# A change to a kernel

A Trainium2 kernel in raw Bass. Each change is traced through the code before it is run; then its result is given, and at the end why.

## The inputs

From the reference program:

~~~python
D_MODEL = 1024
BATCH = 1
SEQ = 512
DEPTH = 2
HEAD_DIM = 64
ROT_DIM = HEAD_DIM // 4
ROPE_THETA = 500000.0
A_GROUPS = ((128, 1), (512, 4), (2048, 16))
A_HEADS = 8
B_HEADS = D_MODEL // (2 * HEAD_DIM)
D_FF = ((8 * D_MODEL // 3 + 255) // 256) * 256
CONV_WIDTH = 3
Q_BLOCK = 128
N_A_LAYERS = DEPTH // 2
N_B_LAYERS = DEPTH - N_A_LAYERS
NORM_EPS = 1e-6
SUBLN_EPS = 1e-5
NEG_INF = -1e30
kernel_name = "yoco_dilated_diffattn_convffn_block"
~~~

The reference program's inputs, by name, type and shape:

~~~text
x: float32 [1, 512, 1024]
c: float32 [1, 1024]
positions: int32 [1, 512]
mod_mix_w: float32 [2, 1024, 3072]
mod_mix_b: float32 [2, 3072]
mod_ffn_w: float32 [2, 1024, 3072]
mod_ffn_b: float32 [2, 3072]
norm_pre_mix: float32 [2, 1024]
norm_post_mix: float32 [2, 1024]
norm_pre_ffn: float32 [2, 1024]
norm_post_ffn: float32 [2, 1024]
ffn_w_gate: float32 [2, 1024, 2816]
ffn_w_up: float32 [2, 1024, 2816]
ffn_conv_w: float32 [2, 3, 2816]
ffn_conv_b: float32 [2, 2816]
ffn_w_down: float32 [2, 2816, 1024]
a_w_qkv: float32 [1, 1024, 4608]
a_w_o: float32 [1, 512, 1024]
kv_norm: float32 [1024]
kv_mod_w: float32 [1024, 2048]
kv_mod_b: float32 [2048]
b_w_k: float32 [1024, 1024]
b_w_v: float32 [1024, 1024]
b_w_q: float32 [1, 1024, 1024]
b_lambda_q1: float32 [1, 64]
b_lambda_k1: float32 [1, 64]
b_lambda_q2: float32 [1, 64]
b_lambda_k2: float32 [1, 64]
b_subln: float32 [1, 128]
b_w_o: float32 [1, 1024, 1024]
~~~

## The kernel

This version passes the check below. Parts that the changes do not touch are left out, as marked.

~~~python
import math
from contextlib import ExitStack
import numpy as np
import concourse.bass as bass
from concourse import mybir
F32 = mybir.dt.float32
F32R = mybir.dt.float32r
BF16 = mybir.dt.bfloat16
I32 = mybir.dt.int32
ALU = mybir.AluOpType
ACT = mybir.ActivationFunctionType
AX = mybir.AxisListType
# ... lines 13 to 27 left out
        self.stream, self.k, self.step, self.before = stream, k, step, before
# ... lines 29 to 39 left out
    def done(self, sig, ahead=0):
        return self._number(sig, ahead, 1)
    def here(self, sig, ahead=0):
        event = self.n.get(sig.stream, 0) + ahead
        return sig.sems[event % sig.k], sig.step
    def at(self, stream, k):
        assert self.turn is None or self.per.get(stream, 0) % k == 0, (stream, k)
        return self.n.get(stream, 0) % k
    def passed(self, stream, events=1):
        self.n[stream] = self.n.get(stream, 0) + events
# ... lines 50 to 71 left out
def yoco_trunk(nc, x, c, positions, mod_mix_w, mod_mix_b, mod_ffn_w, mod_ffn_b,
# ... lines 73 to 76 left out
    _, T, D = x.shape
    FF = ffn_w_gate.shape[2]
    DT = D // P
    FT = FF // P
    NT = T // P
    A_INNER = a_w_o.shape[1]
    PAIRS = A_INNER // P
# ... lines 84 to 89 left out
    assert (T, D, NT) == (512, 1024, CLASSES) and FT == 22 and PAIRS == 4 and HEADS_B == 8
# ... lines 91 to 95 left out
    with ExitStack() as ctx:
# ... lines 97 to 99 left out
        raw = sb("raw", [P, 3, 1024])
        whi = sb("whi", [P, 3, 1024], F32R)
        wlo = sb("wlo", [P, 3, 1024], F32R)
# ... lines 103 to 146 left out
        with l0_mem:
# ... lines 148 to 153 left out
            oA = sb("oA", [P, PAIRS, NT, P], F32, l0_mem)
            masks = sb("masks", [P, (6 * CLASSES + 2) * P], BF16, l0_mem)
        with ExitStack() as o_mem:
            sb("o_before", [P, 2 * DT, T], F32, o_mem)
            ohi = sb("ohi", [P, PAIRS, T], F32R, o_mem)
            olo = sb("olo", [P, PAIRS, T], F32R, o_mem)
# ... lines 160 to 219 left out
        def out_of_class(pair, p):
            if (pair, p) == (PAIRS - 1, CLASSES - 1):
# ... lines 222 to 228 left out
        hi_ready = signal("hi_ready", "chunk")
        lo_ready = signal("lo_ready", "chunk")
# ... lines 231 to 323 left out
        V_HALVES = (0, 0, 1, 1, 1, 1, 2, 2, 1, 1, 2, 0)
# ... lines 325 to 328 left out
        CHUNKS_A = 3 * DT // 2 + 6 * PAIRS + 2 + PAIRS
# ... lines 330 to 336 left out
        def row_of_b(k, slots):
            if k < 3:
                return whi[:, slots[k], :], wlo[:, slots[k], :]
# ... lines 340 to 343 left out
        def value_cols(g):
            return (PAIRS if g == 0 else PAIRS - 1) * P
# ... lines 346 to 357 left out
        def _(sp):
            at = Count(sp)
            def load(src, cols=P):
                sp.wait_ge(*at.done(lo_ready, -3))
                k = src.shape[1]
                dst = raw[:, at.at("chunk", 3), 0:k * cols].rearrange("p (k n) -> p k n", n=cols)
                sp.dma_start(dst, src).then_inc(*at.here(w_landed))
                at.passed("chunk")
            def load_rows(w, kt):
                for k in range(kt):
                    sp.wait_ge(*at.done(lo_ready, -3))
                    sp.dma_start(raw[:, at.at("chunk", 3), :], w[k * P:(k + 1) * P, :]).then_inc(*at.here(w_landed))
# ... lines 370 to 377 left out
            def load_values(g, n):
                sp.wait_ge(*at.done(lo_ready, -3))
                first, cols = (g * 3 + 2) * A_INNER, value_cols(g)
                src = a_w_qkv[0][2 * n * P:(2 * n + 2) * P, first:first + cols]
                sp.dma_start(raw[:, at.at("chunk", 3), 0:2 * cols].rearrange("p (k n) -> p k n", n=cols),
                             src.rearrange("(k p) n -> p k n", p=P)).then_inc(*at.here(w_landed))
                at.passed("chunk")
            def load_last_values(c):
                sp.wait_ge(*at.done(lo_ready, -3))
                for g in (1, 2):
                    first = (g * 3 + 2) * A_INNER + (PAIRS - 1) * P
                    src = a_w_qkv[0][4 * c * P:(4 * c + 4) * P, first:first + P].rearrange("(k p) n -> p k n", p=P)
                    dst = raw[:, at.at("chunk", 3), :].rearrange("p (k g n) -> p k g n", k=4, g=2)[:, :, g - 1, :]
# ... lines 391 to 409 left out
            for pair in range(1, PAIRS):
# ... lines 411 to 413 left out
            load_rows(a_w_o[0], PAIRS)
# ... lines 415 to 448 left out
        def _(pe):
            at = Count(pe)
            def product(out_, w, rhs_hi, rhs_lo, first, last):
                slot, cols = w
                pe.matmul(out_, whi[:, slot, cols], rhs_hi, start=first, stop=False)
                pe.matmul(out_, whi[:, slot, cols], rhs_lo, start=False, stop=False)
                return pe.matmul(out_, wlo[:, slot, cols], rhs_hi, start=False, stop=last)
            def project(rhs, k0, k1, ksteps=DT, first=True, last=True, stride=P, col0=0, done=True, open_=True):
                bank = acc[at.at("bank", 3)]
                slot = at.at("chunk", 3)
                if open_:
                    if first:
                        pe.wait_ge(*at.done(acc_free, -3))
                    pe.wait_ge(*at.done(lo_ready))
                for k in range(k0, k1):
                    mm = product(bank[:], (slot, slice(k * stride + col0, k * stride + col0 + P)), rhs[0](k), rhs[1](k),
# ... lines 465 to 470 left out
            def keep_warm(n, bank=None):
                for _ in range(n):
# ... lines 473 to 499 left out
            def token_products(hi, lo, slot, t, k, first, last):
                return row_products(hi, lo, whi[:, slot, :], wlo[:, slot, :], t, k, first, last)
# ... lines 502 to 507 left out
            def enter(h, buffers):
# ... lines 509 to 514 left out
                for half in range(2):
                    cols = slice(2 * P * half, 2 * P * half + 2 * P)
                    for b in range(3):
                        if half == 0:
                            pe.wait_ge(*at.done(lo_ready, b))
# ... lines 520 to 547 left out
            def token_stage(hi, lo, kt, diags=None, gated=False, norms=True, turn_last=None, lead=1):
                def operands(k, b=0):
                    if gated:
                        pe.wait_ge(*at.done(g_ready, k))
                    pe.wait_ge(*at.done(lo_ready, b))
# ... lines 553 to 621 left out
            def values_chunk(g, c, between=None):
                pe.wait_ge(*at.done(lo_ready))
                slot = at.at("chunk", 3)
                if g == 0 and c in (0, 2):
                    for k in (2 * c, 2 * c + 1):
                        pe.wait_ge(*at.done(h_ready, k))
                        w = slice(k % 2 * value_cols(g), (k % 2 + 1) * value_cols(g))
                        for t in range(NT):
                            for n, (a, b) in enumerate(((hhi, whi), (hhi, wlo), (hlo, whi))):
                                mm = pe.matmul(ps[:, t, 0:value_cols(g)], a[:, k, tile_cols(t)], b[:, slot, w], start=(k == 0 and n == 0), stop=False)
# ... lines 632 to 636 left out
                for t in range(NT):
# ... lines 638 to 643 left out
                    for k in (2 * c, 2 * c + 1):
                        w = slice(k % 2 * value_cols(g), (k % 2 + 1) * value_cols(g))
                        for n, (a, b) in enumerate(((hhi, whi), (hhi, wlo), (hlo, whi))):
                            mm = pe.matmul(ps[:, t, 0:value_cols(g)], a[:, k, tile_cols(t)], b[:, slot, w], start=(k == 0 and n == 0), stop=(k == DT - 1 and n == 2))
# ... lines 648 to 680 left out
            def part(half):
                h = tiles(hhi, hlo)
                bank = ps[:, at.at("abank", 2), :]
                slot = at.at("chunk", 3)
                if half == 0:
                    pe.wait_ge(*at.done(pair_free, -2))
                    pe.wait_ge(*at.done(lo_ready))
                for k in range(half * DT // 2, (half + 1) * DT // 2):
                    mm = product(bank, (slot, slice(k * P, (k + 1) * P)), h[0](k), h[1](k), k == 0, k == DT - 1)
# ... lines 690 to 699 left out
            def values(pair, p, back, ahead=0):
# ... lines 701 to 704 left out
                if pair == PAIRS - 1:
                    pe.wait_ge(*at.done(v_out, p - NT))
                if (pair, p) == (PAIRS - 1, CLASSES - 1):
# ... lines 708 to 716 left out
            def attend_pair(proj, pair):
# ... lines 718 to 749 left out
                def last_values(p, ks=range(DT)):
                    if p:
                        pe.wait_ge(*at.done(v_out, p - 1 - NT))
                    else:
                        pe.wait_ge(*at.done(lo_ready, ks[0] // 4))
                        pe.wait_ge(*at.done(lo_ready, ks[-1] // 4))
                    for k in ks:
                        slot = (at.n["chunk"] + k // 4) % 3
                        w = slice(k % 4 * 2 * P, (k % 4 + 1) * 2 * P)
                        for n, (a, b) in enumerate(((hhi, whi), (hhi, wlo), (hlo, whi))):
                            mm = pe.matmul(ps[:, 0, 0:2 * P], a[:, k, tile_cols(p)], b[:, slot, w], start=(k == 0 and n == 0), stop=(k == DT - 1 and n == 2))
# ... lines 761 to 767 left out
                def lead_of_a(t, k):
                    pe.wait_ge(*at.done(lo_ready, k))
# ... lines 770 to 843 left out
            for pair in range(PAIRS):
                attend_pair(pair < PAIRS - 1, pair)
            def output_of_a():
                slots = [(at.n["chunk"] + k) % 3 for k in range(PAIRS)]
                def products(t, k):
                    if k == PAIRS - 1:
                        return row_products(ohi, olo, last_row_hi, last_row_lo, t, k, False, True)
                    return token_products(ohi, olo, slots[k], t, k, k == 0, False)
                pe.wait_ge(*at.done(o_split, PAIRS))
                pe.wait_ge(*at.done(lo_ready, 3))
# ... lines 854 to 858 left out
                for k in range(PAIRS):
# ... lines 860 to 862 left out
                for k in range(PAIRS):
                    if k == PAIRS - 2:
# ... lines 865 to 867 left out
                at.passed("ojob", PAIRS + 1)
                at.passed("chunk", PAIRS)
# ... lines 870 to 895 left out
            def values_b(g, c, ts):
                slot = at.at("chunk", 3) if g or c == 3 else (at.n["chunk"] + c) % 3
                for t in ts:
                    if g and c == 0:
                        pe.wait_ge(*at.done(v_out, t - NT))
                    for k in (2 * c, 2 * c + 1):
                        w = slice(k % 2 * T, k % 2 * T + T)
                        for n, (a, b) in enumerate(((khi, whi), (khi, wlo), (klo, whi))):
                            mm = pe.matmul(ps[:, V_BANKS[t], :], a[:, k, tile_cols(t)], b[:, slot, w], start=(k == 0 and n == 0), stop=(k == DT - 1 and n == 2))
# ... lines 905 to 908 left out
            def part_of_b(kind, half):
                hi, lo = (khi, klo) if kind else (hhi, hlo)
                bank = ps[:, at.at("abank", 2), :]
                slot = at.at("chunk", 3)
                if half == 0:
                    pe.wait_ge(*at.done(pair_free, -2))
                    pe.wait_ge(*at.done(lo_ready))
                for k in range(half * DT // 2, (half + 1) * DT // 2):
                    mm = product(bank, (slot, slice(k * P, (k + 1) * P)), hi[:, k, :], lo[:, k, :], k == 0, k == DT - 1)
# ... lines 918 to 921 left out
            def enter_b():
                for c in range(3):
                    pe.wait_ge(*at.done(lo_ready, c))
# ... lines 925 to 943 left out
                pe.wait_ge(*at.done(lo_ready))
# ... lines 945 to 957 left out
                for c in range(DT // 2):
                    pe.wait_ge(*at.done(lo_ready))
# ... lines 960 to 1011 left out
            def lead_of_b(t, half, ks):
                slots = [(at.n["chunk"] + k) % 3 for k in range(3)]
                for k in ks:
                    pe.wait_ge(*at.done(lo_ready, k))
# ... lines 1016 to 1057 left out
            def output_of_b():
# ... lines 1059 to 1073 left out
                pe.wait_ge(*at.done(lo_ready, 7))
# ... lines 1075 to 1093 left out
        def _(act):
            at = Count(act)
            def split_last_row_of_a():
                slot = (at.n.get("chunk", 0) + 2) % 3
                act.wait_ge(*at.done(w_landed, 2))
                act.activation(last_row_hi[:], raw[:, slot, :], ACT.Copy).then_inc(*at.here(hi_ready, 2))
            def split_head(ahead=2, values_too=False, used=None):
                slot = (at.n.get("chunk", 0) + ahead) % 3
# ... lines 1102 to 1106 left out
                act.activation(whi[:, slot, :], raw[:, slot, :], ACT.Copy).then_inc(*at.here(hi_ready, ahead))
# ... lines 1108 to 1118 left out
            def token_stage(kt, buffers, norms, split_ahead=0, rows_apart=False):
# ... lines 1120 to 1173 left out
                else:
# ... lines 1175 to 1178 left out
                    if rows_apart:
                        scale_and_round(0, norms[0], 0)
                        square_y(2)
                        for _ in range(3):
# ... lines 1183 to 1310 left out
            def attend_pair(proj, pair):
# ... lines 1312 to 1324 left out
                last = pair == PAIRS - 2
# ... lines 1326 to 1351 left out
                else:
# ... lines 1353 to 1359 left out
                    def last_values(p):
                        act.wait_ge(*(at.done(v_ready) if p < NT - 1 else at.done(chunk_used, 1)))
                        act.activation(vA[:, 1:3, p, (PAIRS - 1) * P:PAIRS * P], ps[:, 0, 0:2 * P].rearrange("p (g n) -> p g n", g=2),
# ... lines 1363 to 1411 left out
            for pair in range(PAIRS):
                attend_pair(pair < PAIRS - 1, pair)
            token_stage(PAIRS, buffers_a, [(hhi, 1, FFN[0])], split_ahead=1)
# ... lines 1415 to 1494 left out
            def split_row(k):
                at.passed("chunk")
                slot = (at.n["chunk"] + 2) % 3
                act.wait_ge(*at.done(w_landed, 2))
                act.activation(row_of_b(k, ())[0], raw[:, slot, :], ACT.Copy).then_inc(*at.here(hi_ready, 2))
# ... lines 1500 to 1552 left out
        def _(dve):
# ... lines 1554 to 1558 left out
            def split_rest(ahead=2):
                slot = (at.n.get("chunk", 0) + ahead) % 3
                dve.wait_ge(*at.done(hi_ready, ahead))
                head = whi[:, slot, :].bitcast(F32)
                dve.tensor_tensor(wlo[:, slot, :], raw[:, slot, :], head, ALU.subtract).then_inc(*at.here(lo_ready, ahead))
# ... lines 1564 to 1576 left out
            def split_last_row_of_a():
                slot = (at.n.get("chunk", 0) + 2) % 3
                dve.wait_ge(*at.done(hi_ready, 2))
                dve.tensor_tensor(last_row_lo[:], raw[:, slot, :], last_row_hi[:].bitcast(F32),
                                  ALU.subtract).then_inc(*at.here(lo_ready, 2))
            def token_stage(kt, buffers, norms, late=None, split_ahead=0, rows_apart=False):
                u, full = buffers
                for k in range(split_ahead, kt - 3):
                    at.passed("chunk")
                    split_rest()
# ... lines 1587 to 1589 left out
                def split_next():
                    at.passed("chunk")
                    split_rest()
# ... lines 1593 to 1627 left out
                def rest(pair, norm, nth, half, order):
# ... lines 1629 to 1632 left out
                    dve.tensor_tensor(lo[:, ks, cols], full[:, nth % 2, ks, :], hi[:, ks, cols].bitcast(F32),
                                      ALU.subtract).then_inc(*at.here(n_ready if half else n_half, order))
# ... lines 1635 to 1642 left out
                else:
# ... lines 1644 to 1667 left out
                    elif len(norms) > 1:
# ... lines 1669 to 1674 left out
                        dve.wait_ge(*at.done(lo_ready, 2))
# ... lines 1676 to 1697 left out
                    else:
# ... lines 1699 to 1704 left out
                        dve.wait_ge(*at.done(lo_ready, 2))
# ... lines 1706 to 1724 left out
            def mod_half(sums, pair, half):
                sum_ = sums[:, 2 * pair:2 * pair + 2, :].rearrange("p a n -> p (a n)")
                slot = at.at("mod", 2)
                dve.wait_ge(*at.done(m_landed))
                for k in range(DT // 2):
                    src, factor = mraw[:, slot, k, :], csil[:, half * DT // 2 + k:half * DT // 2 + k + 1]
# ... lines 1731 to 1773 left out
            chain(dve.tensor_tensor(lams[0:1, 5:6], lams[0:1, 3:4], lams[0:1, 2:3], ALU.subtract))
# ... lines 1775 to 1838 left out
            def h_rest(k, whole):
# ... lines 1840 to 1846 left out
                dve.tensor_tensor(hlo[:, k, :], tmp[:, k % 3, :], hhi[:, k, :].bitcast(F32), ALU.subtract).then_inc(*at.here(h_ready, k))
            start_chain((0, 1), 0, 0, scale_last_tokens)
            start_chain((2, 3), 4, 1)
            split_rest(0)
# ... lines 1851 to 1853 left out
            split_rest(1)
# ... lines 1855 to 1858 left out
            split_rest(2)
# ... lines 1860 to 1862 left out
                h_rest(k, False)
            at.passed("chunk")
            split_rest()
            at.passed("h", DT)
            dve.wait_ge(*at.done(sines_ready, 1))
            chain(dve.tensor_scalar(sinT[:], sinT[:], small[:, RSIGN:RSIGN + 1], None, ALU.mult))
            dve.tensor_scalar(cosT[:], cosT[:], small[:, RMASK:RMASK + 1], small[:, RKEEP:RKEEP + 1], ALU.mult, ALU.add).then_inc(*at.here(tables_ready))
            dve.wait_ge(*at.done(tables_ready))
            partner = [(i + ROT_HALF) % (2 * ROT_HALF) if i < 2 * ROT_HALF else i for i in range(32)]
            def rope(dst, bank, free, ahead=0):
                part, whole = tmp[:, 0, :], tmp[:, 1, :]
                dve.wait_ge(*at.done(chunk_used, ahead))
                dve.wait_ge(*at.done(roped, -1))
                dve.tensor_tensor(whole, bank, cosT[:], ALU.mult)
                dve.stream_shuffle(part, bank, partner).then_inc(*at.here(free))
                dve.wait_ge(*at.done(free))
                chain(dve.tensor_tensor(part, part, sinT[:], ALU.mult))
                dve.tensor_tensor(dst, part, whole, ALU.add).then_inc(*at.here(roped))
                at.passed("rope")
            def rest_of_qk(s):
                g, kind = KINDS[s]
                dve.wait_ge(*at.done(qk_heads))
                if kind:
                    ins = dve.tensor_tensor(klo0[:, g, :], qkB[:, 2 * g + 1, :], khi0[:, g, :].bitcast(F32), ALU.subtract)
                else:
                    ins = dve.scalar_tensor_tensor(qlo[:, g, :], qkB[:, 2 * g, :], SCORE_SCALE, qhi[:, g, :].bitcast(F32),
                                                   ALU.mult, ALU.subtract)
                ins.then_inc(*at.here(qk_rests))
                at.passed("gsplit")
            halves_done = [0]
            def mod_halves(n):
                for _ in range(n):
                    pair, half = divmod(halves_done[0], 2)
                    mod_half(macc, pair % 4, half)
                    halves_done[0] += 1
            def pair_columns(first, n):
                mod_columns(mod_column(first), 2 * n)
            def rope_chunk(s):
                g, kind = KINDS[s]
                rope(qkB[:, 2 * g + kind, :], ps[:, at.at("abank", 2), :], pair_free)
                at.passed("abank")
            def rest_of_chunk():
                at.passed("chunk")
                split_rest()
            def values_chunk(step):
                rest_of_chunk()
                mod_halves(V_HALVES[step])
                if step in (7, 10):
                    pair_columns(0 if step == 7 else 2, 2)
            for step in range(1, 4):
                values_chunk(step)
            def first_pair():
                for s in range(6):
                    g, kind = KINDS[s]
                    rope_chunk(s)
                    rest_of_chunk()
                    rest_of_qk(s)
                dve.wait_ge(*at.done(masks_laid))
            def attend_pair(proj, pair):
                def maxima(p):
                    dve.wait_ge(*at.done(ps_ready, p))
                    for hh in range(2):
                        dve.tensor_tensor_reduce(head_prob(p, hh, proj), head_scores(hh), head_mask(p, hh), -1.0, 3e38,
                                                 ALU.add, ALU.min, nmax[:, hh, p % 2:p % 2 + 1]).then_inc(*at.here(maxed, 2 * p + hh))
                def normalise(p, hh):
                    dve.wait_ge(*at.done(exped, 2 * p + hh))
                    chain(dve.reciprocal(rden[:, p, hh:hh + 1], den[:, p, hh:hh + 1]))
                    weights = head_prob(p, hh, proj)
                    dve.tensor_scalar(weights, weights, rden[:, p, hh:hh + 1], None, ALU.mult).then_inc(*at.here(scaled, 2 * p + hh))
                def rest_of_o(n, src, classes=range(CLASSES)):
                    dve.wait_ge(*at.done(s_chain))
                    at.passed("schain")
                    hi, lo = (a[:, n, :].rearrange("p (i c) -> p c i", c=CLASSES)[:, classes[0]:classes[-1] + 1, :] for a in (ohi, olo))
                    dve.tensor_tensor(lo, src, hi.bitcast(F32), ALU.subtract).then_inc(*at.here(o_split))
                    at.passed("ojob")
                if proj:
                    maxima(0)
                    if pair == 0:
                        pair_columns(4, 2)
                    normalise(0, 0)
# ... lines 1943 to 1965 stand in the diff
                    normalise(3, 0)
                    normalise(3, 1)
# ... lines 1968 to 1980 stand in the diff
                    maxima(0)
                    normalise(0, 0)
                    normalise(0, 1)
                    maxima(1)
                    mod_halves(1)
                    normalise(1, 0)
                    normalise(1, 1)
                    maxima(2)
# ... lines 1989 to 1994 stand in the diff
                    pair_columns(14, 2)
                    rest_of_o(0, oA[:, 0, :, :])
                    rest_of_chunk()
                    normalise(3, 0)
                    rest_of_o(1, oA[:, 1, :, :])
                    normalise(3, 1)
                    rest_of_o(2, oA[:, 2, :, :])
                    dve.wait_ge(*at.done(t_free, -1))
                    post_gain(0, MIX[0], POST_MIX)
                    gain_diagonal(0, 0, tmp[:, 2, :])
                    gain_diagonal(0, 1, tmp[:, 3, :])
                    at.passed("chunk")
                    split_last_row_of_a()
                    rest_of_o(pair, ps[:, 7, 0:3 * P].rearrange("p (c i) -> p c i", i=P), range(3))
                    rest_of_o(pair, ps[:, 4, 0:P].rearrange("p (c i) -> p c i", i=P), (3,))
                    at.passed("tjob", 8 + 2)
                at.passed("unit", 2 * CLASSES)
                at.passed("punit", CLASSES)
            first_pair()
            for step in range(4, 12):
                values_chunk(step)
            for pair in range(PAIRS):
                if pair == PAIRS - 1:
                    pre_scale(1, FFN[0], PRE_FFN)
                    post_gain(1, FFN[0], POST_FFN)
                attend_pair(pair < PAIRS - 1, pair)
            token_stage(PAIRS, buffers_a, [(hhi, hlo, 1, FFN[0])], split_ahead=1)
            def mod_start(pair):
                return MIX[1] + 2 * pair if pair < 12 else KV + 2 * (pair - 12)
            def ffn(layer, pairs, start, gain):
                def tap(t, ft):
                    col = layer * CONV + t * FT + ft
                    return convc[:, col:col + 1]
                def feature_tile(ft):
                    bank = acc[at.at("bank", 3)]
                    dve.wait_ge(*at.done(tap_ready))
                    for t, shift in ((1, 1), (0, 2)):
                        conv = tmp[:, 0, shift:T]
                        ins = dve.scalar_tensor_tensor(conv, bank[:, 0:T - shift], tap(t, ft), conv, ALU.mult, ALU.add)
                        if t:
                            chain(ins)
                    ins.then_inc(*at.here(acc_free))
                    at.passed("chunk")
                    at.passed("bank")
                    bank = acc[at.at("bank", 3)]
                    split_rest()
                    if LAG <= ft < pairs + LAG:
                        mod_columns(start(ft - LAG), 2)
                    if ft < pairs:
                        mod_half(macc, ft % 4, 0)
                    dve.wait_ge(*at.done(gelu_ready))
                    dve.wait_ge(*at.done(chunk_used))
                    if ft:
                        dve.wait_ge(*at.done(g_ready, -1))
                    dve.tensor_tensor(tmp[:, 2, :], bank, tmp[:, 1, :], ALU.mult).then_inc(*at.here(acc_free))
                    at.passed("chunk")
                    at.passed("bank")
                    split_rest()
                    if ft < pairs:
                        mod_half(macc, ft % 4, 1)
                    dve.wait_ge(*at.done(g_hi))
                    dve.tensor_tensor(glo[:, ft, :], tmp[:, 2, :], ghi[:, ft, :].bitcast(F32), ALU.subtract).then_inc(*at.here(g_ready))
                    at.passed("ff")
                    if ft == SPREADS[0] - 1:
                        if layer:
                            dve.wait_ge(*at.done(t_free, -1))
                            post_gain(gain, FFN[1], POST_FFN + DT)
                        gain_diagonal(gain, 0, tmp[:, 3, :])
                    if ft == SPREADS[0]:
                        dve.wait_ge(*at.done(t_ready))
                        gain_diagonal(gain, 1, tmp[:, 3, :])
                    if ft in SPREADS:
                        at.passed("tjob")
                for ft in range(FT):
                    feature_tile(ft)
            def late_mods(k):
                for n in range(PAIRS_LATE // 2 * 4):
                    if n in (0, 1) and k == 3 or n > 1 and k == n + 2:
                        mod_half(macc if n < 4 else macc_late, n // 2 if n < 4 else (n - 4) // 2, n % 2)
            ffn(0, PAIRS_0, mod_start, 1)
# ... lines 2075 to 2079 left out
            def rest_of(kind, head):
                qh, ql, kh, kl = qk_odd if head % 2 else qk_even
                dve.wait_ge(*at.done(qk_hi))
                if kind:
                    ins = dve.tensor_tensor(kl[:], qkB1[:, 1, :], kh[:].bitcast(F32), ALU.subtract)
                else:
                    ins = dve.scalar_tensor_tensor(ql[:], qkB1[:, 0, :], SCORE_SCALE, qh[:].bitcast(F32), ALU.mult, ALU.subtract)
# ... lines 2087 to 2109 left out
            def rest_of_out(head):
                dve.wait_ge(*at.done(s_chain))
                at.passed("schain")
                dve.scalar_tensor_tensor(olo1[:, head, :], ps[:, 5, :], small[:, SUBG:SUBG + 1], ohi1[:, head, :].bitcast(F32),
                                         ALU.mult, ALU.subtract).then_inc(*at.here(b_read))
            def split_row(k):
                at.passed("chunk")
                slot = (at.n["chunk"] + 2) % 3
                dve.wait_ge(*at.done(hi_ready, 2))
                hi, lo = row_of_b(k, ())
                dve.tensor_tensor(lo, raw[:, slot, :], hi.bitcast(F32), ALU.subtract).then_inc(*at.here(lo_ready, 2))
            gain_diagonal(2, 0, tmp[:, 0, :])
            gain_diagonal(2, 1, tmp[:, 1, :])
            for c in range(DT // 2):
                rest_of_chunk()
            at.passed("tjob", 2)
            for kind in (1, 0):
                rope_of_b(kind)
                rest_of_chunk()
                rest_of(kind, 0)
            for c in range(DT // 2):
                rest_of_chunk()
            for head in range(HEADS_B):
# ... lines 2133 to 2142 left out
                if head < HEADS_B - 1:
                    rest_of(1, head + 1)
                    rest_of_chunk()
                join_b(head, 2)
                if head:
                    rest_of_out(head - 1)
                maxima_b(head, 3)
                if head < HEADS_B - 1:
                    rope_of_b(0)
                join_b(head, 3)
                if head < HEADS_B - 1:
                    rest_of(0, head + 1)
                    rest_of_chunk()
                if head >= HEADS_B - 2:
                    split_row(3 if head == HEADS_B - 2 else 6)
            split_row(7)
            rest_of_out(HEADS_B - 1)
            at.passed("unit1", 4 * HEADS_B)
            dve.wait_ge(*at.done(t_free, -1))
            pre_scale(4, FFN[1], PRE_FFN + DT)
            token_stage(HEADS_B, buffers_b, [(hhi, hlo, 4, FFN[1])], split_ahead=HEADS_B - 3, rows_apart=True)
            ffn(1, 4, lambda pair: FFN[1] + 2 * DT + 2 * pair, 3)
            token_stage(FT, buffers_ffn, [])
        @block.gpsimd
        def _(pool):
            at = Count(pool)
            def chain(ins):
                ins.then_inc(*at.here(g_chain))
                pool.wait_ge(*at.done(g_chain))
                at.passed("gchain")
            def select(ap, pattern, base, per_partition, fill, compare=ALU.is_ge):
                return pool.affine_select(out=ap, in_=ap, compare_op=compare, fill=fill, base=base,
                                          pattern=pattern, channel_multiplier=per_partition)
            chain(pool.memset(onesf[:], 1.0))
            chain(pool.memset(neghalf[:], -0.5))
            chain(pool.memset(identf[:], 0.0))
            select(identf[:], [[-1, P]], 0, 1, 1.0, ALU.not_equal).then_inc(*at.here(consts_ready))
            pool.iota(tmp[:, 3, 0:P].bitcast(I32), pattern=[[-1, P]], base=P, channel_multiplier=1).then_inc(*at.here(diffs_ready))
            reach = WINDOW // CLASSES
            chain(pool.memset(band[:], 0.0))
            chain(pool.memset(causal[:], 0.0))
            chain(pool.memset(near[:, 0:P], 0.0))
            for b0, n, low, high in ((0, 3, 0, reach - 1), (3, 1, 0, reach), (4, 3, 1, reach)):
                part = band[:, b0 * P:(b0 + n) * P].rearrange("p (b k) -> p b k", k=P)
                chain(select(part, [[0, n], [-1, P]], -low, 1, MASKED))
                chain(select(part, [[0, n], [1, P]], high, -1, MASKED))
            chain(select(causal[:, 3 * P:4 * P], [[-1, P]], 0, 1, MASKED))
            pool.wait_ge(*at.done(near_ready))
            select(near[:].rearrange("p (b k) -> p b k", k=P), [[0, 2], [-1, P]], 0, 1, MASKED).then_inc(*at.here(masks_ready))
            def rms(dst, sums, at_, more=None):
                dst, sums = dst[:, at_], sums[:, at_]
                if more is None:
                    chain(pool.tensor_scalar(dst, sums, NORM_EPS, None, ALU.add))
                else:
                    chain(pool.tensor_scalar(dst, sums, more, NORM_EPS, ALU.add, ALU.add))
                return pool.tensor_tensor(dst, dst, neghalf[:, at_], ALU.pow)
            def token_stage(norms, halves, order, splits=None):
                def split_rest():
                    at.passed("chunk", splits - at.n.get("chunk", 0))
                    slot = at.at("chunk", 3)
                    pool.wait_ge(*at.done(hi_ready))
                    pool.wait_ge(*at.done(lo_ready, -1))
                    pool.tensor_tensor(wlo[:, slot, :], raw[:, slot, :], whi[:, slot, :].bitcast(F32), ALU.subtract).then_inc(*at.here(lo_ready))
                def of_y(t):
                    pool.wait_ge(*at.done(y_summed, t))
                    rms(Y_RMS, Y_SUM, slice(t, t + 1), Y_SECOND if halves and t == NT - 1 else None).then_inc(*at.here(y_rms, t))
                def of_x(t):
                    pool.wait_ge(*at.done(x_summed, t))
                    rms(X_RMS, X_SUM, slice(t, t + 1)).then_inc(*at.here(x_root, t))
                for kind, t in order:
                    if splits is not None and (kind, t) == order[len(FIRST)]:
                        split_rest()
                    (of_x if kind else of_y)(t)
                at.passed("tok", NT)
                if norms:
                    at.passed("tokx", NT)
            FIRST, SECOND = [(0, 0), (0, 1), (1, 0), (1, 1)], [(0, 2), (0, 3), (1, 2), (1, 3)]
            APART = [(0, 2), (1, 2), (0, 3), (1, 3)]
            pool.wait_ge(*at.done(x_squared, NT - 1))
            rms(X_RMS, X_SUM, slice(0, NT)).then_inc(*at.here(x_scale))
            def fetch_mod(w, col, half):
                pool.wait_ge(*at.done(m_summed, -2))
                src = w[half * DT // 2 * P:(half + 1) * DT // 2 * P, bass.ds(col, 2 * P)].rearrange("(k p) n -> p k n", p=P)
# ... lines 2226 to 2237 stand in the diff
                    w, first = ((mod_ffn_w[1], -DT) if layer else (mod_mix_w[1], 0) if pair < 12 else
                                (kv_mod_w, 12) if pair < PAIRS_0 else (mod_ffn_w[1], PAIRS_0))
                    for half in range(2):
                        fetch_mod(w, (pair - first) * (2 * P), half)
                pairs = 4 if layer else PAIRS_0
                fetch_pair(0)
                for ft in range(FT):
                    at.passed("bank", 2)
                    if ft + 1 < pairs:
                        fetch_pair(ft + 1)
                if not layer:
                    for pair in range(PAIRS_0, PAIRS_0 + PAIRS_LATE):
                        fetch_pair(pair)
            ffn(0)
            token_stage(True, False, FIRST + SECOND, CHUNKS_A + 3 * FT)
            for unit in range(NT * HEADS_B):
                n = unit % NT
                pool.wait_ge(*at.done(o_square))
                chain(pool.tensor_scalar(osum[:, 1, n:n + 1], osum[:, 0, n:n + 1], 1.0 / P, SUBLN_EPS, ALU.mult, ALU.add))
                pool.tensor_tensor(osum[:, 2, n:n + 1], osum[:, 1, n:n + 1], neghalf[:, 0:1], ALU.pow).then_inc(*at.here(o_rms))
                at.passed("unit1")
            token_stage(True, True, FIRST + APART)
            pool.wait_ge(*at.done(x_turned, -1))
            ffn(1)
            token_stage(False, True, [(0, t) for t in range(NT)])
_INS = ['x', 'c', 'positions', 'mod_mix_w', 'mod_mix_b', 'mod_ffn_w', 'mod_ffn_b',
        'norm_pre_mix', 'norm_post_mix', 'norm_pre_ffn', 'norm_post_ffn',
        'ffn_w_gate', 'ffn_w_up', 'ffn_conv_w', 'ffn_conv_b', 'ffn_w_down',
        'a_w_qkv', 'a_w_o', 'kv_norm', 'kv_mod_w', 'kv_mod_b', 'b_w_k', 'b_w_v',
        'b_w_q', 'b_lambda_q1', 'b_lambda_k1', 'b_lambda_q2', 'b_lambda_k2', 'b_subln', 'b_w_o']
_OUT = ((1, 512, 1024), 'float32')
def kernel(**inputs):
    import numpy as _np
    import concourse.bacc as _bacc
    from concourse import mybir as _mybir
    from concourse.bass_utils import run_bass_kernel_spmd as _run
    nc = _bacc.Bacc("TRN2", target_bir_lowering=False, num_devices=1)
    arrays, args = {}, []
    for name in _INS:
        a = _np.ascontiguousarray(inputs[name])
        arrays[f"in_{name}_dram"] = a
        args.append(nc.dram_tensor(f"in_{name}_dram", a.shape, _mybir.dt.from_np(a.dtype), kind="ExternalInput").ap())
    args.append(nc.dram_tensor("out_0_dram", _OUT[0], _mybir.dt.from_np(_np.dtype(_OUT[1])), kind="ExternalOutput").ap())
    yoco_trunk(nc, *args)
    r = _run(nc, [arrays], core_ids=[0])
    return r.results[0]["out_0_dram"]
~~~

## The check

Each version is built for the chip and then run in the instruction-level simulator with its race detector on. The run must end, and the outputs must be finite and agree with the reference within bounds. A version can fail by a data race, a semaphore race, a deadlock, NaN or inf, wrong values, a read of memory that it has not written, or a refusal by the build. The simulator fills memory that was never written with NaN and refuses most reads of bytes that still belong to an earlier tile.

## Change 1, to the kernel above

~~~diff
--- before.py
+++ after.py
@@ -1943,23 +1943,23 @@
                     normalise(0, 1)
                     rope_chunk(0)
                     mod_halves(2 if pair == 1 else 1)
-                    rest_of_chunk()
+                    at.passed("chunk")
                     maxima(1)
                     mod_halves(1)
                     normalise(1, 0)
                     normalise(1, 1)
                     rope_chunk(1)
-                    rest_of_chunk()
+                    at.passed("chunk")
                     mod_halves(1)
                     rope_chunk(2)
                     maxima(2)
-                    rest_of_chunk()
+                    at.passed("chunk")
                     normalise(2, 0)
                     normalise(2, 1)
                     mod_halves(1)
                     rope_chunk(3)
                     mod_halves(1)
-                    rest_of_chunk()
+                    at.passed("chunk")
                     maxima(3)
                     rest_of_qk(0)
                     rest_of_qk(1)
@@ -1968,13 +1968,13 @@
                     rest_of_qk(2)
                     rest_of_qk(3)
                     rope_chunk(4)
-                    rest_of_chunk()
+                    at.passed("chunk")
                     rope_chunk(5)
                     rest_of_qk(4)
                     rest_of_qk(5)
                     at.passed("tjob", 4 * CLASSES)
                     pair_columns(*PAIR_COLUMNS[pair])
-                    rest_of_chunk()
+                    at.passed("chunk")
                     if pair != 1:
                         mod_halves(1)
                 else:
@@ -1989,6 +1989,7 @@
                     mod_halves(1)
                     normalise(2, 0)
                     normalise(2, 1)
+                    dve.wait_ge(*at.done(lo_ready, 2))
                     rest_of_chunk()
                     maxima(3)
                     at.passed("tjob", 8)
@@ -2226,12 +2227,35 @@
                 pool.dma_start(mraw[:, at.at("mod", 2)], src).then_inc(*at.here(m_landed))
                 at.passed("mod")
             pool.wait_ge(*at.done(mods_landed[DT - 1]))
-            for pair in range(4 * PAIRS):
-                for half in range(2):
+            def split_rest():
+                slot = at.at("chunk", 3)
+                pool.wait_ge(*at.done(hi_ready))
+                pool.wait_ge(*at.done(lo_ready, -1))
+                pool.tensor_tensor(wlo[:, slot, :], raw[:, slot, :], whi[:, slot, :].bitcast(F32), ALU.subtract).then_inc(*at.here(lo_ready))
+                at.passed("chunk")
+            fetched = [0]
+            def fetch_halves(n):
+                for _ in range(n):
+                    pair, half = divmod(fetched[0], 2)
                     if pair < 12:
                         fetch_mod(mod_ffn_w[0], pair * 2 * P, half)
                     else:
                         fetch_mod(mod_mix_w[0], 2 * D + (pair - 12) * 2 * P, half)
+                    fetched[0] += 1
+            fetch_halves(2 + sum(V_HALVES))
+            at.passed("chunk", 3 * DT // 2 + 9)
+            for pair in range(PAIRS - 1):
+                fetch_halves(2 if pair == 1 else 1)
+                split_rest()
+                fetch_halves(1)
+                split_rest()
+                fetch_halves(1)
+                split_rest()
+                fetch_halves(2)
+                for _ in range(3):
+                    split_rest()
+                if pair == 0:
+                    fetch_halves(1)
             token_stage(True, False, FIRST + SECOND, CHUNKS_A)
             def ffn(layer):
                 def fetch_pair(pair):
~~~

### Trace

1. The hunks in the diff's order.
 - DVE, `attend_pair`, `proj` branch: six `rest_of_chunk()` become `at.passed("chunk")`. This touches `wlo`, `raw`, `whi`, `hi_ready`, `lo_ready` and slot = chunk % 3.
 - DVE, last pair: `dve.wait_ge(*at.done(lo_ready, 2))` is added before the first `rest_of_chunk()`.
 - Pool: a new `split_rest` writes `wlo` and signals `lo_ready`.
 - Pool: the nest `for pair in range(4 * PAIRS)` / `for half in range(2)` becomes a `fetched` counter, `fetch_halves(n)` and an interleaved schedule. This touches `mraw` (2 slots), `m_landed`, `m_summed` and the Pool chunk count.

2. Does Pool split the same chunks that DVE gave up?
 - DVE splits chunks 0, 1, 2, then `at.passed("chunk")` and `split_rest()` with ahead=2 split chunk 3, leaving n=1.
 - Steps 1 to 3 bring n to 4, `first_pair` to 10, and steps 4 to 11 to 18, so chunks through 20 are split.
 - The first removed call would have set n=19 and split chunk 21.
 - Pool executes `at.passed("chunk", 3 * DT // 2 + 9)` = 12 + 9 = 21, and uses slot 21 % 3 = 0.
 - Three pairs with six splits each cover 21 to 38. DVE passes 18 chunks and reaches n=36.
 - Its added wait names event 36 + 2 = 38, Pool's last. Its next split is n=37 plus 2 = 39. The hand-over closes.

3. Does `token_stage` on Pool still land on its chunk? It runs `at.passed("chunk", splits - at.n.get("chunk", 0))` with splits = CHUNKS_A = 12 + 24 + 2 + 4 = 42. Pool now holds 39, so it adds 3 and stands at 42, as before the change. Closed.

4. Are the new operands legal and ordered?
 - The operands are `wlo[:, slot, :]`, `raw[:, slot, :]` and `whi[:, slot, :].bitcast(F32)`, all in SBUF, and the same expression already runs on Pool in `token_stage`. The Trainium skill's page "GPSIMD Engine Reference" forbids PSUM to this engine, which these operands do not touch, and has it share SBUF interfaces with VectorE, which costs time.
 - `pool.wait_ge(*at.done(hi_ready))` orders the read of `whi`. ACT signals that after reading `raw`, which has landed.
 - `pool.wait_ge(*at.done(lo_ready, -1))` orders the increment after chunk 20 from DVE, and then after each Pool split.
 - The same page warns that consecutive Pool instructions are no barrier between its cores. Here each core works on its own partitions, and the wait on the previous split stands as well.
 - The wait that frees `wlo` from PE's reads is in ACT's `split_head`, whose lines are left out. No fault is shown there.

5. Do the interleaved fetches starve the splits in pair 0?
 - `fetch_mod` begins with `pool.wait_ge(*at.done(m_summed, -2))`, so fetch i needs half i-2 summed.
 - `fetch_halves(2 + sum(V_HALVES))`: the sum is 0+0+1+1+1+1+2+2+1+1+2+0 = 12, so halves 0 to 13 are fetched.
 - DVE uses steps 1 to 11 of V_HALVES, also 12 in total, so halves 0 to 11 are summed. Fetch 13 needs half 11, which is met.
 - Pair 0 on Pool: fetch 14 (needs 12), split 21, fetch 15 (13), split 22, fetch 16 (14), split 23, fetches 17 and 18 (15, 16), splits 24, 25, 26, fetch 19 (17).
 - Pair 0 on DVE: `rope_chunk(0)` uses chunk 18, then half 12; then 13; `rope_chunk(1)` uses chunk 19, then half 14; `rope_chunk(2)` uses chunk 20; half 15; `rope_chunk(3)` uses chunk 21; half 16; ropes 4 and 5 use 22 and 23; `if pair != 1` gives half 17.
 - Chunk 21 needs only half 12, which precedes rope 3. No cycle arises in pair 0.

6. Pair 1.
 - Pool fetches 2 (20, 21), then 22, 23, then 24 and 25, with splits 27 to 32. It skips the final fetch, so 26 halves are fetched.
 - DVE sums 2+1+1+1+1 = 6 halves, 18 to 23, and skips its final one as `pair != 1` is false. That makes 24 summed.
 - Fetched is summed plus 2 again. Closed.

7. Pair 2, the last trip of `for pair in range(PAIRS - 1)`.
 - Pool: `fetch_halves(2 if pair == 1 else 1)` gives half 26, then 27, 28, then 29 and 30. The last line is `if pair == 0:` `fetch_halves(1)`, false for pair 2. That is five fetches, and `fetched[0]` ends at 14+6+6+5 = 31.
 - The removed nest made 4*4*2 = 32 fetches.
 - DVE: 1+1+1+1+1 and then `if pair != 1: mod_halves(1)`, true for pair 2. That is six sums, halves 24 to 29, all fetched.
 - The two conditions agree for pairs 0 and 1 and differ for pair 2. Is half 31 needed?

8. Last pair on DVE.
 - After `maxima(1)`, `mod_halves(1)` takes half 30, which was fetched. After `maxima(2)`, another `mod_halves(1)` takes half 31.
 - `mod_half` executes `dve.wait_ge(*at.done(m_landed))`.
 - `pair_columns(14, 2)` afterwards confirms that pairs 14 and 15, halves 28 to 31, are expected.
 - The only increments of `m_landed` shown are in `fetch_mod`. Pool has issued just events 0 to 30.

9. Can a later fetch supply event 31?
 - The next is `fetch_pair(0)` inside `ffn(0)`, behind `token_stage(True, False, FIRST + SECOND, CHUNKS_A)`.
 - That stage starts with `pool.wait_ge(*at.done(y_summed, t))` for t=0, the sum over the output product of layer A.
 - PE's `output_of_a` first executes `pe.wait_ge(*at.done(o_split, PAIRS))` and `pe.wait_ge(*at.done(lo_ready, 3))`.
 - `o_split` is signalled by `rest_of_o`, whose calls on DVE all stand after the stuck `mod_halves(1)`. The splits of chunks 39 to 41 are also behind it.
 - The cycle is DVE on `m_landed`, Pool on `y_summed`, and PE on `o_split` and `lo_ready` from DVE. No timing lets it through.

10. Remaining place: the added DVE wait on chunk 38. Pool issues that split after fetch 30, which needs half 28, summed in pair 2. The wait could be met, but it stands after the stuck instruction and is never reached.

11. Weighing: chunk numbering, the `lo_ready` hand-over and operand legality hold in the printed lines. The missing 32nd fetch is certain on every schedule and stops DVE in the last pair of layer A before any output exists. The forecast is a hang at DVE's wait for half 31. A race at a `wlo` slot could come earlier only through the unseen `split_head` wait, and nothing printed supports one.

Verdict before the run: it deadlocks (chance of passing: 3 in 100).

### Result

The version deadlocked.

~~~text
DeadlockException: Deadlock detected!
simulate(): machine quiescent with 25 timeline(s) still parked — deadlock:
  core 0 I-10855: parked on SemWait { wait: SyncWait { sync_type: semaphore, id: 113, ant_name: Some("m_landed1"), wait_mode: sem_ge_imm, wait_value: Some(256), wait_reg: None }, receive_overhead_ns: 11 }
  core 0 I-13157: parked on SemWait { wait: SyncWait { sync_type: semaphore, id: 149, ant_name: Some("y_summed"), wait_mode: sem_ge_imm, wait_value: Some(1), wait_reg: None }, receive_overhead_ns: 35 }
  core 0 I-154: parked on SemWait { wait: SyncWait { sync_type: semaphore, id: 104, ant_name: Some("lo_ready"), wait_mode: sem_ge_imm, wait_value: Some(40), wait_reg: None }, receive_overhead_ns: 0 }
  core 0 I-2474: parked on SemWait { wait: SyncWait { sync_type: semaphore, id: 114, ant_name: Some("m_summed"), wait_mode: sem_ge_imm, wait_value: Some(34), wait_reg: None }, receive_overhead_ns: 12 }
[cut]
~~~

## Trying a fix

Steps 7 and 8 found it: the guard `if pair == 0:` leaves 31 fetches. `m_landed1` at 256 is its sixteenth landing, half 31; Pool stands at `y_summed` 1. The list is cut. The trip for pair 2 must fetch once more, matching DVE's `if pair != 1:`.

~~~diff
--- before.py
+++ after.py
@@ -2255,5 +2255,5 @@
                 for _ in range(3):
                     split_rest()
-                if pair == 0:
+                if pair != 1:
                     fetch_halves(1)
             token_stage(True, False, FIRST + SECOND, CHUNKS_A)
~~~

Pool now makes 14+6+6+6 = 32 fetches. Fetch 31 needs half 29, which DVE sums at the end of pair 2 after using chunks whose splits precede this fetch, so no new cycle forms. `mod` enters `ffn(0)` at 32, matching DVE. The remaining risk is a race that the hang hid around the moved splits, since the wait in ACT's `split_head` is left out. The printed hand-over at chunks 38 and 39 is ordered. Chance of passing: 88 in 100.

The patched version passed the check.

The run confirms that with the 32nd fetch in place the program ends in the simulator, without a race and with values within bounds; the patched version was not run on a chip. The patch cures the fault, because the missing data is really fetched. It adds no wait beyond the one on `m_summed` inside the restored fetch, and gives up no part of the change: Pool keeps its eighteen splits.

## Why change 1 failed

A wait for a count is met only if enough increments are issued on a path that does not depend on that wait. The rule here comes from the code's own counts. Before the change the nest of `4 * PAIRS` pairs by two halves fixed the number of fetches at 32, with no condition to match against DVE's. By the code a chip would hang too: no queue ahead of these waits holds the missing increment.

The trace in hindsight. The forecast was right, and steps 7 and 8 decided it. Step 9's Pool link is borne out by the `y_summed` wait, and `lo_ready` at 40 shows that the split of chunk 39 never came. That value is not the PE wait which step 9 quotes: `output_of_a` waits for chunk 41, that is 42, so the printed part of the message does not show PE parked there. Step 9 probably puts PE too late, since DVE stops before `normalise(2, 0)` and `maxima(3)` of the last pair, and PE's `attend_pair` for that pair comes before `output_of_a`. The deadlock does not depend on this. Step 4 left the reuse of `wlo` to the unprinted lines of `split_head`. The passing run of the patched version, with the same Pool splits, shows no race there in the simulator. The message also lists `m_summed` at 34, whose owner it does not name; the trace did not predict it.

To carry over. When one engine's prefetch loop is unrolled into a hand-made schedule, add up its fetches over every trip, conditional ones included, and compare with the old total and with the highest index the consumer waits for.
